# A change to a kernel

A Trainium2 kernel in Tile. Each change is traced through the code before it is run; then its result is given, and at the end why.

## The inputs

From the reference program:

~~~python
D_MODEL = 2048
BATCH = 1
SEQ = 512
DEPTH = 1
CHUNK = 64
PLE_DIM = 256
EPS = 1e-6
A_HEADS = 8
A_HEAD_DIM = 128
A_WIDTH = A_HEADS * A_HEAD_DIM
IDX_HEADS = 16
IDX_DIM = 64
TOPK_MAX = 256
R_HEADS = 8
R_KEY_DIM = 128
R_VAL_DIM = 128
R_WIDTH = R_HEADS * R_VAL_DIM
ROPE_BASE = 10000.0
N_BUCKETS = 32
MAX_DISTANCE = 128
SPLITS = (A_WIDTH, A_WIDTH, A_WIDTH, A_WIDTH,
          IDX_HEADS * IDX_DIM, IDX_DIM, IDX_HEADS,
          R_HEADS * R_KEY_DIM, R_HEADS * R_KEY_DIM,
          R_WIDTH, R_WIDTH,
          D_MODEL, D_MODEL)
IN_WIDTH = int(sum(SPLITS))
SPLIT_POINTS = tuple(int(s) for s in np.cumsum(SPLITS)[:-1])
kernel_name = 'hybrid_dsa_retention_gated_block'
_drawn_inputs = setup_inputs
def setup_inputs(seed: int = 0) -> dict:
    key = jax.random.key(seed)
    ks = jax.random.split(key, 14)
    f32 = jnp.float32
    x = jax.random.normal(ks[0], (BATCH, SEQ, D_MODEL), f32)
    p = jax.random.normal(ks[1], (DEPTH, BATCH, SEQ, PLE_DIM), f32)
    offsets = jax.random.randint(ks[2], (BATCH, 1), 0, 64) * CHUNK
    positions = (offsets + jnp.arange(SEQ)[None, :]).astype(jnp.int32)
    w_in = jax.random.normal(ks[3], (DEPTH, D_MODEL, IN_WIDTH), f32) * D_MODEL ** -0.5
    norm_gain = 1.0 + 0.02 * jax.random.normal(ks[4], (DEPTH, D_MODEL), f32)
    w_a_out = jax.random.normal(ks[5], (DEPTH, A_WIDTH, D_MODEL), f32) * A_WIDTH ** -0.5
    w_b_out = jax.random.normal(ks[6], (DEPTH, R_WIDTH, D_MODEL), f32) * R_WIDTH ** -0.5
    w_o = jax.random.normal(ks[7], (DEPTH, D_MODEL, D_MODEL), f32) * D_MODEL ** -0.5
    ret_gn_gain = 1.0 + 0.02 * jax.random.normal(ks[8], (DEPTH, R_WIDTH), f32)
    w_ple = jax.random.normal(ks[9], (DEPTH, PLE_DIM, D_MODEL), f32) * PLE_DIM ** -0.5
    w_ple_gate = jax.random.normal(ks[10], (DEPTH, D_MODEL, D_MODEL), f32) * D_MODEL ** -0.5
    rel_bias = 0.5 * jax.random.normal(ks[11], (N_BUCKETS, A_HEADS), f32)
    final_gain = 1.0 + 0.02 * jax.random.normal(ks[12], (D_MODEL,), f32)
    return {'x': x, 'p': p, 'positions': positions, 'w_in': w_in, 'norm_gain': norm_gain,
            'w_a_out': w_a_out, 'w_b_out': w_b_out, 'w_o': w_o, 'ret_gn_gain': ret_gn_gain,
            'w_ple': w_ple, 'w_ple_gate': w_ple_gate, 'rel_bias': rel_bias,
            'final_gain': final_gain}
def setup_inputs(seed=0):
    import zlib
    import numpy as np
    out = dict(_drawn_inputs(seed))
    spreads = {}
    factors = {'norm_gain': 4.383, 'ret_gn_gain': 8.0, 'rel_bias': 3.247, 'final_gain': 2.908}
    for name, (base, spread) in spreads.items():
        noise = np.random.default_rng([zlib.crc32(name.encode()), seed]).standard_normal(out[name].shape)
        drawn = base * np.exp(spread * noise) if base else spread * noise
        out[name] = __import__('jax').numpy.asarray(drawn.astype(out[name].dtype))
    for name, factor in factors.items():
        out[name] = (out[name] * factor).astype(out[name].dtype)
    return out
~~~

## The kernel

This version passes the check below. Parts that the changes do not touch are left out, as marked.

~~~python
import collections
import contextlib
import heapq
import math
import concourse.bass as bass
import concourse.tile as tile
from concourse import mybir
from concourse.expressions import RuntimeValue
F32 = mybir.dt.float32
F32R = mybir.dt.float32r
BF = mybir.dt.bfloat16
F16 = mybir.dt.float16
# ... lines 13 to 16 left out
L = 512
# ... lines 18 to 20 left out
NT = L // 128
# ... lines 22 to 33 left out
    fast = False
# ... lines 35 to 39 left out
    fast = True
# ... lines 41 to 53 left out
def block_kernel(tc, flag, cfg, xT, pT, posb, posq, w_in, w_v, w_r0, w_r1, w_ik, w_a, w_b, w_o, w_ple, w_gate,
# ... lines 55 to 57 left out
    fast = cfg.fast
    un_x, un_a, un_m, un_r, un_p = (1.0 / (cfg.w * v) for v in (cfg.x, cfg.a, cfg.m, cfg.r, cfg.p))
    with contextlib.ExitStack() as ctx:
        cp = ctx.enter_context(tc.tile_pool(name="consts", bufs=1))
        up = ctx.enter_context(tc.tile_pool(name="slots", bufs=cfg.u_bufs))
# ... lines 63 to 76 left out
        def P(name):
            return pp.tile([128, L], F32, name=name, tag="p")
# ... lines 79 to 83 left out
        def tok(t):
            return slice(128 * t, 128 * t + 128)
# ... lines 86 to 91 left out
        columns = [0]
        def column(n=1):
            c = slice(columns[0], columns[0] + n)
# ... lines 95 to 115 left out
        state = {"raw": 0, "split": 0, "rate": BG_RATE, "hold": False, "owed": False, "banks": False, "turn": False}
        in_raws, in_big, added = set(), set(), set()
        def raw(src, k0, nk, cols, plus=None):
            raws.append((src, k0, nk, cols, plus))
            return len(raws) - 1
        def block(src, chunks, cols=128):
            ids, k0 = [], 0
            for nk in chunks:
                ids.append(len(units))
                units.append((raw(src, k0, nk, cols), None, nk, cols))
                k0 += nk
            return ids
        def block_pair(s1, s2):
# ... lines 129 to 132 left out
            for r, plus in ((t, b11), (w11, b12), (w21, None), (w22, None), (t, w21), (t, None), (w11, None)):
                units.append((r, plus, 8, 128))
            return list(range(first, first + 7))
        def block_wide_pair(s1, s2):
# ... lines 137 to 142 left out
            for r, plus in ((t, (s1, 0)), (w11, None), (w21, None), (w22, None), (t, (s1, 8)), (t, None), (s, None)):
                units.extend((r[n], plus and (plus[0], plus[1] + k), 2, 512) for n, k in enumerate(ks))
# ... lines 145 to 147 left out
        def add_block(r, b):
            src, k0 = b
            _, _, nk, cols, _ = raws[r]
# ... lines 151 to 201 left out
        todo = collections.deque()
# ... lines 203 to 211 left out
        def step():
# ... lines 213 to 215 left out
            f = todo.popleft() if todo else None
# ... lines 217 to 222 left out
        def drain():
            while todo or soon:
# ... lines 225 to 227 left out
        def gemms(jobs, ahead=None, order=None, each=None, apart=0):
            pss = [P(j[4]) for j in jobs]
# ... lines 230 to 232 left out
            for s in order:
                if s < apart:
# ... lines 235 to 237 left out
                    for term in range(3):
                        for ps, seq, (_, w, parts, c, _) in zip(pss, seqs, jobs):
# ... lines 240 to 245 left out
                for ps, seq, (_, w, parts, c, _) in zip(pss, seqs, jobs):
# ... lines 247 to 259 left out
            return pss
        ALL = slice(0, L)
        def gemm(ids, parts, name, c=ALL, order=None, each=None):
            return gemms([(ids, slice(0, 128), parts, c, name)], order=order, each=each)[0]
        LO, HI = slice(0, 256), slice(256, 512)
        PRODUCTS = ("s3", "a11", "a12", "s4", "s2", "a22", "s1")
        RUNS = [(n, part) for part, ns in enumerate(((0, 1), (0, 1), (2, 3), (2, 3, 4), (4, 5), (5, 6), (6,)))
                for n in ns]
        RUNS = [(n, part % 2) for n, part in RUNS]
        SPLIT_AT = {0: 3, 2: 4, 3: 4, 4: 5, 7: 6, 8: 7, 10: 8, 12: 9}
        LOAD_AT = (0, 2, 4, 6, 8, 10, 12)
        def gemm_pair(ids, X, done, late=False, turned=False):
            p, v, q, r = (P("ps_" + n) for n in ("p", "v", "q", "r"))
# ... lines 273 to 307 left out
            banks = (v, p, q, r, p, v, p)
            runs = [(n, part, range(8)) for n, part in RUNS]
            if late:
                runs[0:4] = [(n, part, ks) for ks in (range(7), (7,)) for n, part, _ in runs[0:4]]
            ended = [0] * 7
            count = 0
            for at, (n, part, ks) in enumerate(runs):
                at = max(at - 4, 0) if late else at
                i, o = ids[n], banks[n]
# ... lines 317 to 320 left out
                if waiting and state["banks"] and 4 <= at <= 9:
# ... lines 322 to 324 left out
                for k in ks:
# ... lines 326 to 328 left out
                    for j, (co, src) in enumerate(moving):
# ... lines 330 to 336 left out
        def combos(lo, hi, name, keep=None, by=1.0, checked=False):
# ... lines 338 to 348 left out
            def sums(k):
# ... lines 350 to 355 left out
            def one(k, i):
# ... lines 357 to 359 left out
                elif i == 1:
                    sums(k)
# ... lines 362 to 400 left out
        u_rv = [block(w, (2,) * 8, n) for w, n in zip((w_r0, w_r1), RV)]
        u_av = block_wide_pair(w_v[0], w_v[1])
        u_r, u_g = [], []
        for h in range(NH):
            u_r.append(block_pair(col(RQ, h), col(RK, h)))
            for n in (2 * h, 2 * h + 1):
                g, m = ((GB, 2 * n), (GA, 2 * n - 16))[n >= 8]
                u_g.append(block_pair(col(g, m), col(g, m + 1)))
# ... lines 409 to 432 left out
        for k in range(KT):
            if k in (1, 2, 3, 4, 5, 7, 9, 11, 13, 15):
                load_to(state["raw"] + 1)
            if k < 10:
                t = U("xk")
                sp.dma_start(t, xT[:, k, :])
                xs.append(t)
# ... lines 440 to 461 left out
        ps_w = P("ps_warm")
# ... lines 463 to 465 left out
        def x_split(k):
# ... lines 467 to 470 left out
            hparts.append((h, l))
        def rstd_nat(name, ts=range(NT)):
            ps = P("ps_ms")
            for t in ts:
                pe.matmul(ps[:, t:t + 1], acc[0][:, tok(t)], ones[:, 0:1], start=True, stop=True)
            r = cp.tile([128, NT], F32, name=name)
            c = slice(ts[0], ts[-1] + 1)
# ... lines 478 to 480 left out
        def bcast(r, name, ts=range(NT)):
            ps = P("ps_bc")
            n = slice(ts[0], ts[-1] + 1)
# ... lines 484 to 486 left out
            for t in ts:
                for i, v in enumerate((rh, rl)):
                    pe.matmul(ps[:, tok(t)], v[:, t:t + 1].to_broadcast([128, 128]), identr, start=(i == 0), stop=(i == 1))
            o = U(name)
            c = slice(128 * ts[0], 128 * ts[-1] + 128)
# ... lines 492 to 503 left out
        for k in range(2, KT):
            todo.append(lambda k=k: x_split(k))
            if k == 2:
                todo.extend([None] * 3)
            else:
                todo.extend([None, None if k % 2 else lambda k=k: rms_acc(xs[k // 2 - 2], k // 2 - 2)] + [None] * (k < 6))
        for k in range(6, KT):
            todo.extend([lambda k=k: rms_acc(xs[k], k), None])
        ps_ikw, *ps_iqs = gemms([(u_ik, slice(0, 128), hparts, ALL, "ps_ikw")]
                                 + [(u_ik, slice(a, a + 128), hparts, slice(128, L), "ps_iq") for a in (128, 256, 384)], 2, apart=1)
        def iq_split(ps):
            if fast:
# ... lines 516 to 519 left out
                for l, h, o, i in ((ta, ta, slice(64, 128), slice(0, 64)), (tz, tz, slice(0, 64), slice(64, 128))):
# ... lines 521 to 530 left out
        R = {}
        kraw = U("kraw")
        act.activation(kraw, ps_ikw, AF.Copy, scale=un_x)
        ix = [iq_split(ps) for ps in ps_iqs[0:2]] + [[]]
        later(12, lambda i=ix[2]: i.extend(iq_split(ps_iqs[2])))
        def f_sum():
            dve.tensor_add(acc[0], acc[0], acc[1])
        def f_rnat():
            R["nat"] = rstd_nat("r_nat")
            acc[0] = acc[1] = None
            r2w = cp.tile([128, NT], F32, name="r2w")
            dve.tensor_mul(r2w, R["nat"], R["nat"])
            dve.tensor_scalar(r2w, r2w, 2.0 ** -5, None, op0=OP.mult)
            R["r2w"] = r2w
            if fast:
                R["natx"] = cp.tile([128, NT], F32, name="natx")
                dve.tensor_scalar(R["natx"], R["nat"], un_x, None, op0=OP.mult)
                rms = column(NT)
                dve.reciprocal(rms, R["nat"])
                dve.tensor_scalar(rms, rms, 64.0, None, op0=OP.mult)
                dve.tensor_scalar(column(NT), R["nat"], 4.0, None, op0=OP.mult)
                dve.tensor_copy(column(KT), ng)
                dve.tensor_scalar(gn, gn, cfg.a, None, op0=OP.mult)
            else:
                R["natx"] = R["nat"]
        wq = cp.tile([128, NT, 16], F32, name="wq")
        def f_keys1():
            ps = P("ps_kn")
            for t in range(NT):
                pe.transpose(ps[:, tok(t)], kraw[:, tok(t)], ident)
# ... lines 561 to 563 left out
            for t in range(NT):
                c = slice(128 * t, 128 * t + 64)
                dve.tensor_scalar(kn[:, c], ps[:, c], R["nat"][:, t:t + 1], None, op0=OP.mult)
                dve.tensor_scalar(wq[:, t, :], ps[:, 128 * t + 64:128 * t + 80], R["r2w"][:, t:t + 1], None,
# ... lines 568 to 570 left out
            R["pkn"] = ps
# ... lines 572 to 574 left out
            R["k"] = kn, kmv, krs
        def f_keys2():
            kn, kmv, krs = R["k"]
            kd = U("kd")
            for t in range(NT):
                c = slice(128 * t, 128 * t + 64)
# ... lines 581 to 583 left out
            R["kd"] = kd
        def f_values():
            v = U("rvx")
            for t in range(NT):
                act.activation(v[:, 48 * t:48 * t + 48], R["pkn"][:, 128 * t + 80:128 * t + 128], AF.Copy,
                               scale=R["nat"][:, t:t + 1])
# ... lines 590 to 595 left out
        def f_keys3():
            ps = P("ps_kT")
            for t in range(NT):
                pe.transpose(ps[:, tok(t)], R["kd"][:, tok(t)], ident)
            if fast:
                ikh, ikl = pair(U("ik"))
                act.activation(ikh, ps, AF.Copy, scale=INDEX_K)
                low_part(ikl, ps, ikh, INDEX_K, True)
            else:
                ikh = U("ikh", F32R)
                ikl = U("ikl", F32R)
                act.activation(ikh, ps, AF.Copy)
                dve.tensor_sub(ikl, ps, ikh.bitcast(F32))
            R["ik"] = ikh, ikl
        relf = U("relf")
        thr = cp.tile([128, 128], F32, name="thr")
        d2 = cp.tile([128, 2, 32], F16, name="d2")
        d_back = cp.tile([128, 1], F32, name="d_back")
        def f_bcast():
            R["b"] = bcast(R["nat"], "r_b")[0]
        def f_pos():
            rel_i = U("rel_i", I32)
            pool.tensor_tensor(rel_i, pos_i, pos_i[:, 0:1].to_broadcast([128, L]), op=OP.subtract)
            dve.tensor_copy(relf, rel_i)
            pool.tensor_tensor(posq_i, posq_i, pos_i[:, 0:1].to_broadcast([128, 128]), op=OP.subtract)
            dve.tensor_copy(thr, posq_i)
            dve.tensor_scalar(thr, thr, tb[:, 64:65], -1.0, op0=OP.add, op1=OP.mult)
            dl = R["dl"] = cp.tile([128, 32], F32, name="dl")
            dve.scalar_tensor_tensor(dl, tb[:, 32:64], tb[:, 65:66], tb[:, 0:32], op0=OP.mult, op1=OP.add)
            da = U("da")[:, 0:32]
            dve.scalar_tensor_tensor(da, dl, -1.0, dl, op0=OP.mult, op1=OP.max)
            d8 = R["d8"] = S("d8", 8)
            dve.max(d8, da)
        def f_table1():
            R["pd"] = P("ps_d")
            pe.matmul(R["pd"][:, 0:128], R["d8"][:, 0:1].to_broadcast([128, 128]), ident, start=True, stop=True)
        def f_table2():
            d8, dl = R["d8"], R["dl"]
            dve.max(d8, R["pd"][:, 0:128])
            e = cp.tile([128, 1], F32, name="d_exp")
            dve.tensor_scalar(e.bitcast(I32), d8[:, 0:1].bitcast(I32), 0x7F800000, None, op0=OP.bitwise_and)
            dve.tensor_scalar(e, e, 2.0 ** -100, None, op0=OP.max)
            up_to = cp.tile([128, 1], F32, name="d_up")
            dve.tensor_scalar(up_to.bitcast(I32), e.bitcast(I32), -1.0, 268.0 * 2 ** 23, op0=OP.mult, op1=OP.add)
            dve.tensor_scalar(d_back.bitcast(I32), e.bitcast(I32), 1.0, (-5.0 if fast else -15.0) * 2 ** 23, op0=OP.mult, op1=OP.add)
            if fast:
                dve.tensor_copy(column(), e)
            dve.tensor_scalar(dl, dl, up_to, None, op0=OP.mult)
            dve.tensor_copy(d2[:, 0, :], dl)
            dve.tensor_sub(dl, dl, d2[:, 0, :])
            dve.tensor_copy(d2[:, 1, :], dl)
        def f_rope1():
            ang = U("ang")
            dve.tensor_copy(ang, pos_i)
            dve.tensor_scalar(ang, ang, invf, None, op0=OP.mult)
            kk = U("kk")
            dve.tensor_scalar(kk, ang, TWO_PI_INV, ROUND, op0=OP.mult, op1=OP.add)
            dve.tensor_scalar(kk, kk, ROUND, None, op0=OP.subtract)
            R["ang"], R["kk"] = ang, kk
        def f_turns(i):
            ang = R["ang"]
            for c in (PI_A, PI_B, PI_C, PI_D)[2 * i:2 * i + 2]:
                dve.scalar_tensor_tensor(ang, R["kk"], -c, ang, op0=OP.mult, op1=OP.add)
            if i:
                dve.tensor_scalar(ang, ang, PI_CLAMP, -PI_CLAMP, op0=OP.min, op1=OP.max)
        def f_rope2():
            ang = R["ang"]
            st = U("st")
            act.activation(st, ang, AF.Sin)
            dve.scalar_tensor_tensor(ang, ang, -1.0, ang, op0=OP.mult, op1=OP.max)
            ct = U("ct")
            act.activation(ct, ang, AF.Sin, scale=-1.0, bias=halfpi)
            dve.tensor_scalar(st[0:64, :], st[0:64, :], -un_x, None, op0=OP.mult)
            if fast:
                dve.tensor_scalar(st[64:128, :], st[64:128, :], un_x, None, op0=OP.mult)
                dve.tensor_scalar(ct, ct, un_x, None, op0=OP.mult)
            R["ct"], R["st"] = ct, st
        rd = dp.tile([2, NT, 128, L], F32, name="rd")
        act.activation(identr, ident, AF.Copy)
        N3 = [None] * 3
        todo.extend(N3 * 2 + [f_sum] + N3 * 3 + [f_rnat] + N3 * 3 + [f_bcast, None, f_keys1] + N3 * 3 + [f_keys2] + N3 * 2 + [f_keys3] + N3 + [f_values] + N3)
        later(80, f_pos)
        later(88, f_table1)
        later(92, f_table2)
        later(96, f_rope1)
# ... lines 681 to 693 stand in the diff
                R["isc"] = B("isc")
            a = R["isc"][:, IOFF[t]:IOFF[t] + ln]
            if n == 0:
# ... lines 697 to 705 stand in the diff
        x_away = [(n, k) for k in range(cfg.x_away) for n in PRODUCTS[4:]]
        hd = dp.tile([len(x_away), 128, L], F32, name="hd") if x_away else None
        x_at = {nk: hd[i] for i, nk in enumerate(x_away)}
        xn = {}
        def xn_load(k):
            for i in (k, k + 8):
                xn[i] = U("xn")
                sp.dma_start(xn[i], xT[:, i, :])
        def xn_norm(k):
            for i in (k, k + 8):
                dve.scalar_tensor_tensor(xn[i], xn[i], ng[:, i:i + 1], R["b"], op0=OP.mult, op1=OP.mult)
        Xh, h_step = combos(lambda k: xn[k], lambda k: xn[k + 8], "h", lambda n, k: x_at.get((n, k)))
        def x_steps(k):
            load = [lambda: xn_load(k + 1)] if k < 7 else []
            return load + [lambda: xn_norm(k)] + [lambda i=i: h_step(k, i) for i in range(X_STEPS)]
        for m in range(3):
            index_tile(m, ix[m])
        for m in range(3, 8):
            ix = iq_split(gemm(u_iq[m], hparts, "ps_iq", slice(128, L)))
            index_tile(m, ix)
        mneg = cp.tile([128, 1280], BF, name="mneg")
        def f_masks():
            for t in range(1, NT):
                o = IOFF[t] + 128 * t + 64
                dve.memset(R["isc"][0:64, o:o + 64], -3.2e38)
            dve.memset(mneg[:, 0:128], 0.0)
            dve.memset(mneg[0:64, 64:128], NEG)
        todo.append(f_masks)
        state["rate"] = BG_RATES[0]
        def topk_round(t, last):
            a = R["isc"][:, IOFF[t]:IOFF[t] + 128 * (t + 1)]
            m8 = S("m8", 8)
            dve.max(m8, a)
            dve.match_replace(out=a, in_to_replace=m8, in_values=a, imm_value=-3.39e38)
            if last:
                dve.tensor_scalar(mneg[:, TOFF[t]:TOFF[t] + 128 * (t + 1)], a, -3.3e38, NEG,
                                  op0=OP.is_gt, op1=OP.mult)
        scr = dp.tile([NH, 128, 1280], F32, name="scr")
        bias_e = {}
        def bias_mask(b, i, big):
            t, gs = b
            ln = 128 * (t + 1)
            per = 1024 // ln
            if i == 0:
                if big:
                    t2 = bp.tile([128, 2560], F16, name="mk", tag="b")
                    bias_e[b] = [t2[:, 0:1024], t2[:, 1024:2048]]
                else:
                    bias_e[b] = []
            if i % per == 0 and not big:
                bias_e[b].append(up.tile([128, 1024], F16, name="mk2", tag="u"))
            q = 4 * gs[i // 4] + i % 4
            act.activation(bias_e[b][i // per][:, ln * (i % per):ln * (i % per + 1)], relf[:, :ln], AF.Sign,
                           bias=thr[:, q:q + 1])
        def bias_mm(b):
            t, gs = b
            ln = 128 * (t + 1)
            mk = bias_e.pop(b)
            per = 1024 // ln
            ps = P("ps_bias")
            for n in range(len(gs)):
                for i in range(2):
                    for j in range(4):
                        m = 4 * n + j
                        pe.matmul(ps[32 * j:32 * j + 32, ln * n:ln * n + ln], d2[:, i, :], mk[m // per][:, ln * (m % per):ln * (m % per + 1)],
                                  start=(i == 0), stop=(i == 1), tile_position=(0, 32 * j))
            return ps
        def bias_out(b, ps):
            t, gs = b
            ln = 128 * (t + 1)
            e = U("bev")
            act.activation(e[:, :ln * len(gs)], ps[:, :ln * len(gs)], AF.Copy, scale=d_back)
            for n, g in enumerate(gs):
                dst = bass.AP(tensor=scr.tensor, offset=scr.offset + 16 * (g % 8) * 1280 + TOFF[t],
                              ap=[[1280, 16], [128 * 1280, NH], [1, ln]])
                later(14 + 4 * n, lambda dst=dst, n=n: pool.dma_start(out=dst, in_=e[:, ln * n:ln * n + ln]))
        def bias_banks(banks):
            for b, ps in [(b, bias_mm(b)) for b in banks]:
                bias_out(b, ps)
        def topk_halves(r, t):
            a = R["isc"][:, IOFF[t]:IOFF[t] + 128 * (t + 1)]
            m8 = []
            def largest():
                m8.append(S("m8", 8))
# ... lines 790 to 798 left out
        for r in range(16):
            for t in range(1, NT):
                f = lambda r=r, t=t: topk_round(t, r == 15)
                halves[f] = topk_halves(r, t)
                rounds.append(f)
        bg.append(lambda: xn_load(0))
        for k in range(8):
            bg.extend(x_steps(k))
        bg.extend([lambda: None] * 3)
        bg.extend(rounds)
        n_behind = [-len(bg)]
        if not fast:
            bg.append(lambda: state.update(rate=BG_RATES[3]))
        banks = [(t, tuple(range(8 * t + g, 8 * t + g + n))) for t, n in reversed(tuple(enumerate((4, 2, 1, 1))))
                 for g in range(0, 8, n)]
        for n in range(0, len(banks), 4):
            run = banks[n:n + 4]
            bg.extend([lambda b=b, i=i, j=j: bias_mask(b, i, j > 1 and not fast) for j, b in enumerate(run)
                       for i in range(4 * len(b[1]))])
            bg.append(lambda run=run: waiting.append(run))
# ... lines 819 to 835 left out
        def values(ids, n, each=lambda s: None):
            pss = [P("ps_vn") for _ in range(NT)]
            seq = ksteps(ids)
            for s, (i, k) in enumerate(seq):
# ... lines 840 to 844 left out
                for t in range(NT):
                    o = pss[t][:, 0:n]
                    pe.matmul(o, a[:, tok(t)], h[:, k], start=(s == 0), stop=False)
                    pe.matmul(o, a[:, tok(t)], l[:, k], start=False, stop=False)
                    pe.matmul(o, b[:, tok(t)], h[:, k], start=False, stop=(s == KT - 1))
                    step()
                each(s)
            return pss
        def normal(ps, t, n):
            v = U("rv")
            act.activation(v[:, 0:n], ps[:, 0:n], AF.Copy, scale=R["natx"][:, t:t + 1])
# ... lines 856 to 858 left out
        def retention(h):
            hc = slice(128 * (h % 4), 128 * (h % 4) + 128)
# ... lines 861 to 865 left out
            ct, st = R["ct"], R["st"]
# ... lines 867 to 886 left out
            def scores():
                ps = E["ps"] = P("ps_rs")
                for t in range(NT):
                    pe.matmul(ps[:, tok(t)], E[1][:, tok(t)], E[0][:, tok(t)], start=True, stop=True)
            def decay():
                at = E["at"] = U("at")
                dve.tensor_mul(at.rearrange("p (t q) -> p t q", t=NT), E["ps"].rearrange("p (t q) -> p t q", t=NT),
                               dect[:, None, 0:128].to_broadcast([128, NT, 128]))
            def keys(i):
                if i == 0:
                    ps = E["pk"] = P("ps_t")
                    for t in range(3):
                        pe.transpose(ps[:, tok(t)], E[1][:, tok(t)], ident)
# ... lines 900 to 902 left out
            def states(i):
                if i == 0:
                    ps = E["ps"] = P("ps_kv")
                    for t in range(3):
                        pe.matmul(ps[:, tok(t)], E["kn"][:, tok(t)], rv[:, tok(t)], start=True, stop=True)
# ... lines 908 to 910 left out
                else:
                    for t in (1, 2):
                        dve.scalar_tensor_tensor(E["s"][:, tok(t)], E["s"][:, tok(t - 1)], g128, E["ps"][:, tok(t)],
                                                 op0=OP.mult, op1=OP.add)
            def values_out(t):
                if t == 0:
                    E["py"] = P("ps_y")
                    E["st"] = S("gst", 24)
                    E["mv"] = S("gmv", 8)
                o = E["py"][:, tok(t)]
                pe.matmul(o, E["at"][:, tok(t)], rv[:, tok(t)], start=True, stop=(t == 0))
                if t:
                    pe.matmul(o, E["qt"][:, tok(t - 1)], E["s"][:, tok(t - 1)], start=False, stop=True)
            def norm():
                st, mv, py = E["st"], E["mv"], E["py"]
                for t in range(NT):
                    dve.bn_stats(st[:, 6 * t:6 * t + 6], py[:, tok(t)])
# ... lines 928 to 933 left out
            def scale():
                mv, rs = E["mv"], E["rs"]
                yn = U("yn")
                for t in range(NT):
                    dve.tensor_scalar(yn[:, tok(t)], E["py"][:, tok(t)], mv[:, 2 * t:2 * t + 1], rs[:, t:t + 1],
# ... lines 939 to 950 left out
            steps += [(n, lambda i=i: states(i)) for i, n in enumerate((42, 44, 46))]
# ... lines 952 to 961 left out
        for i in range(2):
# ... lines 963 to 967 left out
            for t, ps in enumerate(values(u_rv[i], RV[i], each)):
# ... lines 969 to 997 left out
        def values_pair(ids):
            banks = {}
            E = {}
            def copy(n, b):
                E[n] = [U(n) for _ in range(2)]
                for j in range(2):
                    act.activation(E[n][j], banks[b][j], AF.Copy)
            def out(f, b, n, i, half, at=(0, 0), *rest):
                for j in range(2):
                    later(at[j], lambda j=j: value_out(i, 2 * half + j, f, banks[b][j], E[n][j], *(rest or ((2, 3, 10),))))
            def last():
                copy("e3", "p")
                for f, b, n, half, at in ((dve.tensor_sub, "p", "pv", 1, (2, 6)), (dve.tensor_add, "r", "e3", 0, (10, 16))):
                    for j in range(2):
                        low = LAST_LOWS[2 * half + j] - at[j]
                        later(at[j], lambda f=f, b=b, n=n, half=half, j=j, low=low: value_out(
                            1, 2 * half + j, f, banks[b][j], E[n][j], (6, low, low + 13) if fast else (6, 9, 22), True))
# ... lines 1015 to 1022 left out
            for n, b in enumerate("vpqrpvp"):
                if b not in banks:
                    banks[b] = [P("ps_v" + b) for _ in range(2)]
                seq = ksteps(ids[n])
                for s, (i, k) in enumerate(seq):
# ... lines 1028 to 1033 left out
                    for j in range(2):
                        a, c = x[:, tok(j)], x[:, tok(2 + j)]
                        o = banks[b][j]
# ... lines 1037 to 1051 left out
        def gate_pair(ids, finish):
            if state["banks"]:
# ... lines 1054 to 1070 left out
        if fast:
            while len(bg) > n_behind[0]:
                late_rounds.extend(halves[bg.popleft()])
# ... lines 1074 to 1089 left out
        state["banks"] = True
        for n, u in enumerate(u_rz):
# ... lines 1092 to 1118 left out
        def attention_head(h):
            hc = slice(128 * (h % 4), 128 * (h % 4) + 128)
            E = {}
            mx = S("mx", 4)
            sums = S("sums", 4)
# ... lines 1124 to 1133 left out
            def values_load(i):
                if h % 4 == 0:
# ... lines 1136 to 1138 left out
                    av.append(t)
                    sp.dma_start(t.bitcast(F32) if i < 6 and not fast else t, vd[h // 4, i])
                if fast and i == NT - 1:
                    E["v"] = tuple(zip(*(pair(t) for t in av)))
# ... lines 1143 to 1146 left out
            def logits(t):
                ln = 128 * (t + 1)
                ps = P("ps_l")
                if t or fast:
                    three(ps[:, :ln], E["aqs"], E["aks"], tok(t), slice(0, ln))
                else:
                    pe.matmul(ps[:, :ln], E["aq"][:, tok(t)], E["ak"][:, 0:ln], start=True, stop=True)
                lg = E["bm"][:, TOFF[t]:TOFF[t] + ln]
                dve.tensor_tensor_reduce(out=lg, in0=ps[:, :ln], in1=lg, scale=1.0, scalar=-3e38,
                                         op0=OP.add, op1=OP.max, accum_out=mx[:, t:t + 1])
            def exps():
# ... lines 1158 to 1160 left out
                for t in range(NT):
                    lg = E["bm"][:, TOFF[t]:TOFF[t] + 128 * (t + 1)]
                    act.activation(lg, lg, AF.Exp, bias=nm[:, t:t + 1], scale=by, accum_out=sums[:, t:t + 1])
            def normalize():
                ri = S("ri", 4)
                dve.reciprocal(ri, sums)
# ... lines 1167 to 1169 left out
            def turn(i):
                ps = E["pt", i] = P("ps_pt")
                js = [(0, t) for t in range(4)] if i == 0 else [(1, 1), (1, 2), (1, 3), (3, 3)] if i == 1 \
                    else [(2, 2), (2, 3)]
                for n, (j, t) in enumerate(js):
                    pe.transpose(ps[:, tok(n)], E["bm"][:, TOFF[t] + 128 * j:TOFF[t] + 128 * j + 128], ident)
# ... lines 1176 to 1191 left out
            def low(i):
                n = (512, 384, 256)[i]
                c = slice(JOFF[i], JOFF[i] + n)
# ... lines 1195 to 1203 left out
            def outs(n):
                if n == 0:
                    E["po"] = P("ps_o")
# ... lines 1207 to 1219 left out
            def gate(i):
# ... lines 1221 to 1225 left out
                else:
                    aparts.append(split(E["z"], "a", gain=cfg.a))
            steps = [(-18, loads)] + [(-5, lambda: parts("aq")), (-4, lambda: parts("ak"))] * (not fast) + [(1, mask)]
            steps += [(2 * i, lambda i=i: values_load(i)) for i in range(NT if fast else 7)]
            steps += [(n, lambda t=t: logits(t)) for t, n in enumerate((6, 7, 8, 9))]
            steps += [(10, exps), (13, normalize), (15, lambda: gate(0))]
            steps += [(19, lambda i=i: turn(i)) for i in range(3)]
            steps += [(n, lambda i=i: high(i)) for i, n in enumerate((20, 20, 21))]
            steps += [(n, lambda i=i: low(i)) for i, n in enumerate((21, 21, 22))]
            steps += [(n, lambda i=i: outs(i)) for i, n in enumerate((25, 25, 27, 27))]
# ... lines 1236 to 1238 left out
        def b_load(h):
            t = U("bk")
            sp.dma_start(t, bd[h])
            later(25, lambda: bparts.append(split(t, "b", 1, gn[:, h:h + 1])))
        for n in range(NH // 2):
            if n == NH // 2 - 1:
                while bg or waiting:
                    bg.popleft()() if bg else bias_banks(waiting.popleft())
                todo.extend([late_round] * len(late_rounds))
# ... lines 1248 to 1253 left out
        def gate_load(m):
            if m < 16:
                gates.append(U("sg"))
# ... lines 1257 to 1272 left out
        for m in PAIRED:
# ... lines 1274 to 1281 left out
            if m >= 8:
                todo.extend([lambda k=m - 8, i=i: x_step(k, i) for i in (1, 0, 2, 3)])
# ... lines 1284 to 1288 left out
        for m in range(8):
# ... lines 1290 to 1303 left out
            if m == 7:
                todo.extend([None] * 24)
                for k in range(2):
                    t = U("pk")
                    sp.dma_start(t, pT[:, k, :])
                    todo.append(lambda t=t: pparts.append(split(t, "p", 1, gain=cfg.p)))
                todo.extend([None] * 20)
            gemm_pair(u_d[m], Xm, done, late=(m == 0))
        R_ORDER = [k + 8 * i for i in range(2) for k in range(7)] + [7, 15]
        todo.extend([lambda k=k: r_split(k) for k in R_ORDER])
# ... lines 1314 to 1316 left out
        for n, k in enumerate(SUM_ORDER):
            for i, at in ((0, 0), (2, 2), (3, 5)):
                later(18 + 8 * n + at, lambda k=k, i=i: r_sums(k, i))
        for m in range(MF):
# ... lines 1321 to 1325 left out
            ps = P("ps_pw")
# ... lines 1327 to 1337 left out
        A, C3 = slice(0, 384), slice(384, 512)
        ypair = {}
        BOTH = slice(0, 2 * L)
# ... lines 1341 to 1352 left out
        def finish_pair(n, s):
# ... lines 1354 to 1369 left out
            def sums():
# ... lines 1371 to 1376 left out
            for i, f in zip(at, (mul, own, add, squares, lambda: gains(0), lambda: gains(1), sums)):
# ... lines 1378 to 1401 left out
        for n, u in enumerate(u_ep):
# ... lines 1403 to 1423 left out
        def b_rms():
            ps = P("ps_mb")
            pe.matmul(ps[:, 0:1], acc[0][:, C3], ones[:, 0:1], start=True, stop=True)
            dve.tensor_scalar(r3[:, 2:3], ps[:, 0:1], 1.0 / D, EPS, op0=OP.mult, op1=OP.add)
        def turn_r():
            ps = P("ps_rn")
            for j in range(4):
                pe.transpose(ps[:, tok(j)], (rt if fast else ys)[MF + j][:, C3], ident)
            act.activation(rn, ps, AF.Copy)
        N2 = [None] * 2
        todo.extend(N2 + [lambda k=k: p_load(k) for k in range(2)])
        for m in range(6):
            todo.extend([lambda m=m: y_load(m)] + N2)
        todo.extend([None] * 6 + [b_sum])
        for m in (6, 8, 10):
            todo.extend(N2 + [lambda m=m: y_load(m)])
        todo.extend([lambda j=j: residual(MF + j) for j in range(4)])
        todo.extend([None] * 4 + [b_rms, None, None, turn_r])
        def wide(ids, parts, pss, ms, natural):
            seq = ksteps(ids)
            for s, (i, k) in enumerate(seq):
# ... lines 1445 to 1451 left out
                for ps, j in zip(pss, ms):
# ... lines 1453 to 1456 left out
                    else:
                        pe.matmul(ps[:, A], h[:, k, tok(j)], a, start=first, stop=False)
                        pe.matmul(ps[:, A], h[:, k, tok(j)], b, start=False, stop=False)
                        pe.matmul(ps[:, A], l[:, k, tok(j)], a, start=False, stop=last)
# ... lines 1461 to 1481 left out
        def judge2():
            F["pe"] = [P("ps_e") for _ in range(2)]
            for ps, c in zip(F["pe"], (slice(0, L), slice(L, STATS))):
# ... lines 1485 to 1494 left out
        pgs = [P("ps_pg") for _ in range(4)]
# ... lines 1496 to 1498 left out
        sg = [U("sg") for _ in range(4)]
        for j in range(4):
            act.activation(sg[j][:, A], pgs[j][:, A], AF.Sigmoid, scale=un_r)
        def sq_add(j):
            dve.tensor_add(acc[0][:, A], acc[0][:, A], sg[j][:, A])
        for j in range(4):
            pw = P("ps_pw")
            wide(u_t[1], pparts, [pw], [j], False)
            y = ys[MF + j]
            mul_scaled(sg[j][:, A], pw[:, A], sg[j][:, A], un_p)
            (pool if j == 1 else dve).tensor_add(y[:, A], (rt[MF + j] if fast else y)[:, A], sg[j][:, A])
            act.activation(sg[j][:, A], y[:, A], AF.Square)
            if j == 1:
                sq_add(0)
            if j == 2 and fast:
                judge2()
        for j in range(1, 4):
            sq_add(j)
        for j in range(4):
            y = ys[MF + j]
            act.activation(y[:, A], y[:, A], AF.Copy, scale=fg[:, MF + j:MF + j + 1])
        if fast:
            registers = nc.alloc_registers("flag")
            later(15, lambda: load_flag(ET.DVE, ET.Activation, ET.Pool, ET.SP))
        todo.extend([None] * 6 + [a_rms, judge3 if fast else None, None, a_bc])
        todo.extend([lambda m=m: (a_out(m), a_out(m + 1)) for m in range(0, 16, 2)])
        pg, pw = P("ps_tg"), [P("ps_tw") for _ in range(2)]
        wide(u_t[0], rparts, [pg], [0], True)
        s = U("sg")
        act.activation(s, pg, AF.Sigmoid, scale=un_r)
        act.activation(wact[:, 0:1], ones[:, 0:1], AF.Sqrt)
        seq = ksteps(u_t[1])
        split_to(len(units))
        for c, o in zip((LO, HI), pw):
            for n, (i, k) in enumerate(seq):
                h, l = loaded[i]
                a, b = pparts[n][0][:, C3], pparts[n][1][:, C3]
                pe.matmul(o[:, LO], a, h[:, k, c], start=(n == 0), stop=False)
                pe.matmul(o[:, LO], a, l[:, k, c], start=False, stop=False)
                pe.matmul(o[:, LO], b, h[:, k, c], start=False, stop=(n == 1))
                step()
        drain()
        pns = [P("ps_yn") for _ in range(MF // 4)]
        for m in range(MF):
            pe.transpose(pns[m // 4][:, tok(m % 4)], ys[m][:, C3], ident)
        if fast:
            load_flag(ET.PE)
        sq = U("sq")
        for i, c in enumerate((LO, HI)):
            mul_scaled(s[:, c], pw[i][:, LO], s[:, c], un_p)
            dve.tensor_add(s[:, c], s[:, c], rn[:, c])
            act.activation(sq[:, c], s[:, c], AF.Square, accum_out=r3[:, i:i + 1])
        e = r3[:, 2:3]
        dve.scalar_tensor_tensor(e, r3[:, 0:1], 1.0 / D, e, op0=OP.mult, op1=OP.add)
        rms, rl = cp.tile([128, 1], F32, name="rms"), cp.tile([128, 1], F32, name="rl")
        act.activation(rms, r3[:, 1:2], AF.Sqrt, scale=1.0 / D, bias=e)
        sf = U("sf")
        dve.tensor_mul(sf, s, fgn)
        dve.reciprocal(rl, rms)
        for c in (LO, HI):
            act.activation(sf[:, c], sf[:, c], AF.Copy, scale=rl)
        sp.dma_start(out_b[:, MF * 128:], sf)
        for q in range(MF // 4):
            o = U("yo")
            if q == 1:
                act.activation(o, pns[q], AF.Copy, scale=rl)
            else:
                dve.tensor_scalar(o, pns[q], rl, None, op0=OP.mult)
            (sp, act, act)[q].dma_start(out_b[:, L * q:L * q + L], o)
        if fast:
            return RuntimeValue.of_register_unchecked(registers, min_val=0, max_val=1)
RV = 480, 496
MF = 12
ME = 4
DONE_AT = (1, 2, 3, 6, 7, 8, 9), (3, 5, 8, 25, 31, 34, 36), (3, 5, 8, 18, 20, 21, 23)
SUM_ORDER = (0, 1, 2, 3, 5, 6, 7, 4)
IN_RAWS = 2
AHEAD = 3
LOADS = 5
BG_RATE = 4
BG_RATES = (2, 5, 40, 7, 6)
ADD_LAG = 24
X_BACK = (4, 6, 8, 10, 12, 14, 22, 24, 26, 28, 30, 32)
# ... lines 1582 to 1587 stand in the diff
ROUNDS_AT = 19, 44
ROUNDS_IN_HEAD = 15, 44, 106, 106
QK_LOW = 5, 9
THR = [None, -90, -63, -45, -31, -22, -15, -11, -7, -6, -5, -4, -3, -2, -1, 0,
       1, 2, 3, 4, 5, 6, 7, 8, 12, 16, 23, 32, 46, 64, 91]
ROW = [15, 14, 13, 12, 11, 10, 9, 8, 7, 6, 5, 4, 3, 2, 1, 0,
       17, 18, 19, 20, 21, 22, 23, 24, 25, 26, 27, 28, 29, 30, 31]
def _layout(x, p, positions, w_in, norm_gain, w_a_out, w_b_out, w_o, ret_gn_gain,
            w_ple, w_ple_gate, rel_bias, final_gain):
    import numpy as np
    f32 = np.float32
    def tiles(w, c=128):
        k, n = w.shape
        return np.ascontiguousarray(w.reshape(k // 128, 128, n // c, c).transpose(2, 1, 0, 3))
    def chans(v):
        return v.reshape(-1, 128).T
    w = np.asarray(w_in)[0]
    o = {}
    o["xT"] = np.ascontiguousarray(np.asarray(x)[0].T.reshape(KT, 128, L).transpose(1, 0, 2))
    o["pT"] = np.ascontiguousarray(np.asarray(p)[0, 0].T.reshape(2, 128, L).transpose(1, 0, 2))
    pos = np.asarray(positions)[0]
    o["posb"] = np.ascontiguousarray(np.broadcast_to(pos[None, :], (128, L)))
    o["posq"] = np.ascontiguousarray(np.repeat(pos.reshape(128, 4).T, 32, axis=0))
    o["w_in"] = np.concatenate([tiles(w[:, a:b]) for a, b in
                                ((0, 2048), (3072, 5120), (5200, 7248), (8272, 13392))])
    o["w_v"] = tiles(w[:, 2048:3072], 512)
    rv = w[:, 7248:8272].reshape(D, 2, 512)
    for i in range(2):
        o[f"w_r{i}"] = tiles(rv[:, i, :RV[i]], RV[i])[0]
    o["w_ik"] = np.ascontiguousarray(
        np.concatenate([w[:, 5120:5200], rv[:, 0, RV[0]:], rv[:, 1, RV[1]:], w[:, 4096:4480]],
                       axis=1).reshape(KT, 128, 512).transpose(1, 0, 2))
    o["w_a"] = tiles(np.asarray(w_a_out)[0])
    o["w_b"] = tiles(np.asarray(w_b_out)[0])
    o["w_o"] = tiles(np.asarray(w_o)[0])
    o["w_ple"] = np.ascontiguousarray(
        np.asarray(w_ple)[0].reshape(2, 128, 16, 128).transpose(1, 2, 0, 3).reshape(128, 32, 128))
    o["w_gate"] = tiles(np.asarray(w_ple_gate)[0])
    o["w_gt"] = tiles(np.asarray(w_ple_gate)[0][:, 1536:], 512)
    o["w_pt"] = tiles(np.asarray(w_ple)[0][:, 1536:], 512)
    o["fgb"] = np.ascontiguousarray(np.broadcast_to(np.asarray(final_gain)[None, 1536:], (128, 512)))
    tab = np.asarray(rel_bias)
    t = np.zeros((128, 66), f32)
    for q in range(4):
        for b in range(31):
            t[32 * q + b, 8 * q:8 * q + 8] = tab[ROW[b]]
            t[32 * q + b, 32 + 8 * q:40 + 8 * q] = tab[ROW[b - 1]]
        t[32 * q:32 * q + 32, 64] = [-1e9] + [i - 0.5 for i in THR[1:]] + [1e9]
        t[32 * q:32 * q + 32, 65] = [1.0] + [-1.0] * 31
    o["tab"] = t
    o["gains"] = np.ascontiguousarray(np.concatenate(
        [chans(np.asarray(norm_gain)[0]), chans(np.asarray(final_gain)), chans(np.asarray(ret_gn_gain)[0])], axis=1))
    c = np.zeros((128, 130), f32)
    c[:, :128] = np.eye(128)
    c[:, 128] = np.tile((10000.0 ** (-np.arange(64) / 64.0)).astype(f32), 2)
    c[:, 129] = math.pi / 2
    o["cst"] = c
    s = np.arange(128)[:, None]
    q = np.arange(128)[None, :]
    dec = np.zeros((128, NH, 257))
    for h in range(NH):
        g = math.log(1.0 - 2.0 ** (-5.0 - h))
        dec[:, h, :128] = np.where(q // 64 >= s // 64, np.exp(g * np.abs(q - s)), 0.0) * 128.0 ** -0.5
        dec[:, h, 128:256] = np.exp(g * (q + 1.0))
        dec[:, h, 256] = np.exp(g * (127.0 - s[:, 0])) * 128.0 ** -0.5
    o["dec"] = dec.astype(f32)
    return o
OUTS = {"y": (128, MF, 384), "ya": (128, 16 - MF, 384), "yb": (128, D)}
def _assemble(y, ya, yb):
    import numpy as np
    def rows(t):
        return t.transpose(2, 1, 0).reshape(t.shape[2], -1)
    return np.concatenate([np.concatenate([rows(y), rows(ya)], axis=1), yb])[None]
def kernel(**inputs):
    import numpy as np
    import concourse.bacc as bacc
    from concourse.bass_utils import run_bass_kernel_spmd
    arrays = _layout(**inputs)
    nc = bacc.Bacc("TRN2", target_bir_lowering=False, num_devices=1, dynamic_dma_scratch_size=1024)
    args = [nc.dram_tensor(n, a.shape, mybir.dt.from_np(a.dtype), kind="ExternalInput").ap()
            for n, a in arrays.items()]
    for n, shape in OUTS.items():
        args.append(nc.dram_tensor(n, shape, F32, kind="ExternalOutput").ap())
# ... lines 1671 to 1678 left out
~~~

## The check

Each version is built for the chip and then run in the instruction-level simulator with its race detector on. The run must end, and the outputs must be finite and agree with the reference within bounds. A version can fail by a data race, a semaphore race, a deadlock, NaN or inf, wrong values, a read of memory that it has not written, or a refusal by the build. The simulator fills memory that was never written with NaN and refuses most reads of bytes that still belong to an earlier tile. Tile gives a tile its slot at its first write; tiles of one tag take their slots in the order in which the code first writes them, while other ready work may be reordered; a deadlock over slots is found when the kernel is built.

## Change 1, to the kernel above

~~~diff
--- before.py
+++ after.py
@@ -681,13 +681,14 @@
         later(104, lambda: f_turns(0))
         later(112, lambda: f_turns(1))
         later(120, f_rope2)
-        def index_score(n, lhsT, t):
+        def index_mm(ps, n, lhsT, t):
             ikh, ikl = R["ik"]
             ln = 128 * (t + 1)
-            ps = P("ps_is")
             q = lhsT[:, tok(t)]
             pe.matmul(ps[:, :ln], q, ikh[:, :ln], start=True, stop=False)
             pe.matmul(ps[:, :ln], q, ikl[:, :ln], start=False, stop=True)
+        def index_sum(ps, n, t):
+            ln = 128 * (t + 1)
             rl = U("relu")
             act.activation(rl[:, :ln], ps[:, :ln], AF.Relu)
             if n == 0 and t == 1:
@@ -697,9 +698,33 @@
                 dve.tensor_scalar(a, rl[:, :ln], wq[:, t, n:n + 1], None, op0=OP.mult)
             else:
                 dve.scalar_tensor_tensor(a, rl[:, :ln], wq[:, t, n:n + 1], a, op0=OP.mult, op1=OP.add)
+        def index_score(n, lhsT, t):
+            ps = P("ps_is")
+            index_mm(ps, n, lhsT, t)
+            index_sum(ps, n, t)
+        def index_rows(banks, m, ix, ts):
+            ikh, ikl = R["ik"]
+            for t in ts:
+                ln = 128 * (t + 1)
+                pss = banks[t] = [P("ps_is") for _ in range(2)]
+                for i, (rows, k) in enumerate(((0, ikh), (1, ikh), (0, ikl))):
+                    for s in range(2):
+                        r = slice(64, 128) if rows != s else slice(0, 64)
+                        pe.matmul(pss[s][:, :ln], ix[s][r, tok(t)], k[r, :ln], start=(i == 0), stop=(i == 2))
         def index_tile(m, ix):
             if m > 1:
-                todo.extend(N3)
+                todo.extend(N3[fast:])
+            if fast:
+                banks = {}
+                runs = BATCHES[m]
+                rows = [lambda ts=ts: index_rows(banks, m, ix, ts) for ts in runs]
+                todo.append(rows[0])
+                for n, ts in enumerate(runs):
+                    sums = [lambda s=s, t=t: index_sum(banks[t][s], 2 * m + s, t) for t in ts for s in range(2)]
+                    if n + 1 < len(runs):
+                        sums[-1] = lambda f=sums[-1], g=rows[n + 1]: (f(), g())
+                    todo.extend(sums)
+                return
             for s in range(2):
                 for t in range(1, NT):
                     todo.append(lambda s=s, t=t: index_score(2 * m + s, ix[s], t))
@@ -1582,6 +1607,7 @@
 HEAD = 13
 WARM = 11
 MANUAL = True
+BATCHES = [((1,), (2, 3))] * 8
 LAST_LOWS = 44, 100, 15, 22
 QUERIES = 18
 ROTATE_AT = (0, 3, 5, 7), (8, 9, 11, 13)
~~~

### Trace

1. The diff, hunk by hunk.
- Hunk 1: `index_score` is split into `index_mm` (the two matmuls, `ps` passed in) and `index_sum` (Relu into a `U("relu")` tile, weighted add into `R["isc"]`).
- Hunk 2a: `index_score` is rebuilt from the two parts with its own `P("ps_is")`. Only the non-fast path reaches it.
- Hunk 2b: new `index_rows` takes two PSUM tiles of tag "p" per `t`, each `[128, 512]` fp32, one bank. It issues 6 matmuls per `t` with operands on partitions 0-63 or 64-127 (K=64) of `ix[s]`, `ikh`, `ikl`.
- Hunk 2c: `index_tile` pads with `N3[fast:]`. In fast mode it queues rows and sums through `todo`.
- Hunk 3: `BATCHES = [((1,), (2, 3))] * 8`.

2. Non-fast path. `N3[False:]` is `N3[0:]`, three entries as before. `index_score` issues the same tile, matmuls and sum in the same order, so this path is unchanged. `N3[True:]` gives two entries, which moves only the pacing.

3. What the fast matmuls compute. Old, per head `s`: `q` covers all 128 partitions against `ikh` and `ikl`, so the bank holds q_lo·ikh_lo + q_hi·ikh_hi + q_lo·ikl_lo + q_hi·ikl_hi, with lo = 0:64 and hi = 64:128. New, with `r = slice(64, 128) if rows != s else slice(0, 64)`:
- i=0 (rows 0, ikh): s=0 uses lo, s=1 uses hi.
- i=1 (rows 1, ikh): s=0 uses hi, s=1 uses lo.
- i=2 (rows 0, ikl): s=0 uses lo, s=1 uses hi.
Head s=0 loses q_hi·ikl_hi and head s=1 loses q_lo·ikl_lo. Does the lost term matter? The printed line of `iq_split` is `for l, h, o, i in ((ta, ta, slice(64, 128), slice(0, 64)), (tz, tz, slice(0, 64), slice(64, 128)))`. The projection holds two heads of 64 dims, the first on 0:64 and the second on 64:128. For `ta` the input half is 0:64 and the other half 64:128, and for `tz` the reverse. This fits a layout where each head's high part stays on its own half and its low part goes to the other half. The dropped term is then low×low for both heads, and the kept ones are high×high, low×high and high×low, the three-term scheme the kernel uses elsewhere (`three`, `values`). The body of the loop is left out, so which half carries which part is not printed. The mirror in `rows != s` matches the mirror in the printed tuple: the kept `ikl` term sits on half `i` for both heads.

4. Size of the lost term if it is low×low. `ikh, ikl = pair(U("ik"))` packs two parts into one fp32 slot, so each is 2 bytes wide. A low part is about 2^-11 (fp16) or 2^-8 (bf16) of its value, so the product is at most about 2^-16 relative. The scores only feed the top-k selection, where such a shift could swap only near ties. This does not amount to a likely mismatch.

5. Accumulation flags. For t=1 the issue order is pss0 start, pss1 start, pss0, pss1, pss0 stop, pss1 stop. Can one `start` clear the other group's bits? The Trainium skill, "PSUM — Partial Sum Buffer", says a first matmul clears the written bits only in the bank holding its output. `pss[0]` and `pss[1]` are separate live tiles in separate banks, so each group keeps its bits. All three matmuls of a group write `[:, :ln]` on 128 partitions, with ln = 256, 384, 512, at most one bank.

6. Row tiles and banks. Operands starting at partition 0 and at 64 with K=64 are different PE row tiles. The Trainium skill, "PSUM — Partial Sum Buffer", states that different row tiles must not access the same bank at the same time, that software has to synchronise them, and that two such writes into one bank × quadrant raise the collision error or give wrong sums. The sequence for one `t`:
- mm1: row 0 → bank A (pss0)
- mm2: row 64 → bank B (pss1)
- mm3: row 64 → bank A
- mm4: row 0 → bank B
- mm5: row 0 → bank A
- mm6: row 64 → bank B
Neighbours always use different banks, which is the visible intent. Bank A, however, is written by mm1 (row 0), mm3 (row 64) and mm5 (row 0), all on 128 output partitions, so on all four quadrants. Bank B alternates the same way.

7. Is mm3 kept apart from mm1? Both are TensorE instructions on one tile, and Tile gives two such instructions queue order only, with no semaphore. The diff adds no manual dependency or wait. The Trainium skill, "TensorE: Matmul & The Clock Gate", says matmuls start and end in program order, and that matmuls on different row groups run concurrently with starts a few ns apart. So mm2 starts while mm1 runs, and mm3 follows mm2 on the same row tile. An informal timing argument exists: mm3 streams after mm2, by which time mm1 is nearly done. But start order and end order do not say that mm1's last writes have landed before mm3's first, and no completion wait sits between them. The pair mm1/mm3 is two writes from different row tiles into one bank that nothing but the queue orders. It recurs at mm3/mm5, mm2/mm4 and mm4/mm6, for every `t` and `m`. The old code used full 128-row matmuls on these banks, and `bias_mm` uses column tiles, which may share a bank, so this case is new.

8. PSUM slots. For m=0: rows for t=1 take 2 banks. sums (s0,t1) and (s1,t1) follow, and the last is chained with rows for t=2,3, which take 4 banks. Four sums then release them. One call of `index_rows` takes at most 4 banks, alongside tiles of the code running then, such as a gemm's tile or the four `ps_vn` of `values`, and any other "p" tile not yet read. Every reader is queued directly behind its writer, and nothing it needs depends on a later "p" tile. The `bufs` of `pp` is left out, so the total cannot be formed, and no cycle shows in the printed lines.

9. Order of the sums. For each `t`, n=2m precedes n=2m+1, so n=0 writes `a` before n=1 adds to it. The first sum is (n=0, t=1), which allocates `R["isc"]`. `banks[t]` is set by `index_rows` before its sums pop. `ix[2]` is read inside the lambda, after its `later(12, ...)` fill, as before. `R["ik"]` is set by `f_keys3`, earlier in `todo`. Query columns `tok(t)` for t ≥ 1 are those the old code read. Start partitions 0 and 64 agree between `ix[s][r]` and `k[r]`, which makes a legal tile position.

10. Weighing. Values, flags, indices and first writes close. A slot deadlock is possible but not shown. The one fault in the printed code is the unordered pair of row-tile writes into one bank, first met at mm1/mm3 for m=0, t=1 and present on every schedule. The forecast is a failure by PSUM bank conflict, with a fair chance that the intervening matmul counts as ordering and the version passes.

Verdict before the run: it fails with a data race (chance of passing: 36 in 100).

### Result

The version failed with a data race.

~~~text
PsumBankConflict: PSUM bank conflict (core 0): PE WRITE(ps_is_870) and the earlier PE WRITE(ps_is_870) both use PSUM bank 4, partitions 0-31, and nothing orders them: the earlier instruction is PE instruction #764 and engine PE is only synchronized with PE instructions through #714. PSUM collision: two Tensor Engine matmuls from different row tiles (stationary operands at SBUF partitions 0 and 64, tiling mode 64x128) write the same PSUM bank quadrant (partitions 0-127 and 0-127) without ordering. The PE array runs different row tiles of one tiling mode concurrently; on trn2 this is NRT error 1004 (PSUM_COLLISION) at 4 or more fp32 columns per matmul and silently wrong sums at 1-2 columns.
Prior Instruction I-872 :  PE Matmult wait:S[Activation_49]>=64 out=[dt.float32@ps_is_870_set:[[512, 128], [1, 256]]] in=[dt.float16@ik_826_set:[[1024, 64], [1, 256]], dt.float16@taz_529_set+128:[[1024, 64], [1, 128]]] start_tensor_calc=True stop_tensor_calc=False tile_size=(64, 128) tile_position=(0, 0) ldweights=False 
Current Instruction I-874 :  PE Matmult out=[dt.float32@ps_is_870_set:[[512, 128], [1, 256]]] in=[dt.float16@ik_826_set+65536:[[1024, 64], [1, 256]], dt.float16@taz_529_set+65664:[[1024, 64], [1, 128]]] start_tensor_calc=False stop_tensor_calc=False tile_size=(64, 128) tile_position=(64, 0) ldweights=False 
~~~

## Trying a fix

Step 7 found it. The message's I-872 (`tile_position=(0, 0)`, start) and I-874 (`(64, 0)`) are its mm1 and mm3, both on `ps_is_870` in bank 4 for t=1. A repair must never give one bank two row tiles of one tiling mode.

~~~diff
--- before.py
+++ after.py
@@ -708,8 +708,8 @@
                 ln = 128 * (t + 1)
                 pss = banks[t] = [P("ps_is") for _ in range(2)]
-                for i, (rows, k) in enumerate(((0, ikh), (1, ikh), (0, ikl))):
+                for i, k in enumerate((ikh, ikl)):
                     for s in range(2):
-                        r = slice(64, 128) if rows != s else slice(0, 64)
-                        pe.matmul(pss[s][:, :ln], ix[s][r, tok(t)], k[r, :ln], start=(i == 0), stop=(i == 2))
+                        r = slice(64 * s, 64 * s + 64) if i else slice(0, 128)
+                        pe.matmul(pss[s][:, :ln], ix[s][r, tok(t)], k[r, :ln], start=(i == 0), stop=(i == 1))
         def index_tile(m, ix):
             if m > 1:
~~~

One 128-row matmul against `ikh` gives the sum of the two former halves. The `ikl` halves stay row-tiled, head 0 on rows 0-63 and head 1 on rows 64-127, each in its own bank, so the three terms per head remain. The main risk is that the check also objects to a full-array write followed by a 64-row write in one bank, though these differ in tiling mode and share rows. PSUM slots are as before; a hidden slot deadlock weighs less. Chance of passing: 82 in 100.

The patched version passed the check.

The run confirms that the pair is gone and shows no second fault; the patched version was not run on a chip. The patch cures the fault: each bank gets a full-array write and one row tile. It gives up the row tiling of the two `ikh` terms, not that of the `ikl` halves. "must never give one bank two row tiles" is too strong: the message objects to them "without ordering", so a completion wait would also serve.

## Why change 1 failed

The deciding rule is in the message and in the Trainium skill, "PSUM — Partial Sum Buffer": different row tiles must not access one bank at once, and software must synchronise them. A matmul into another bank between them is no such synchronisation. Before the change, the full 128-row matmuls (`q = lhsT[:, tok(t)]`) kept row tiles out of these banks. On trn2 overlapping writes of this width raise error 1004.

The trace in hindsight. Steps 6 and 7 decided it, and they hold: they named the pair and the missing wait. The result settles the doubt in steps 7 and 10: the intervening matmul does not count as ordering for the checker. Steps 3 and 4 rested on the left-out body of `iq_split`. The message shows fp16 operands, and the patched version passes while dropping the same `ikl` halves, which supports the low×low reading without printing it. Step 8 rested on the unprinted `bufs` of `pp`. The patched version takes the same "p" tiles and built without deadlock. No second fault was named.

To carry over. When a matmul is split into pieces with K below 128 whose operands start at different partitions, list per PSUM bank which row tiles write it. Alternating banks in issue order does not order two row tiles of one tiling mode that write the same quadrant of a bank: unless they are merged into one full-array matmul as in the patch, such row tiles need separate banks or quadrants, or a wait or an explicit drain between them.
